# A change to a kernel

A Trainium2 kernel in raw Bass. Each change is traced through the code before it is run; then its result is given, and at the end why.

## The inputs

From the reference program:

~~~python
D_MODEL = 1024
BATCH = 1
SEQ = 128
DEPTH = 1
DEC_BATCH = 1
DEC_SEQ = 512
PAST_LEN = 128
GRID_W = 64
D_CONV = D_MODEL // 2
CONV_GROUPS = 8
CONV_WIDTH = 3
GLA_HEADS = 4
GLA_DV = (D_MODEL - D_CONV) // GLA_HEADS
GLA_DK = GLA_DV // 2
GLA_DK_TOT = GLA_HEADS * GLA_DK
GLA_DV_TOT = GLA_HEADS * GLA_DV
GLA_LOW_RANK = 16
GLA_TAU = 16.0
GLA_CHUNK = 64
N_EXPERTS = 16
EC_CAPACITY_FACTOR = 2
D_EXPERT = 1024
N_MOD = 6
EPS = 1e-6
SPLIT_SIZES = (D_CONV, D_CONV, D_CONV, GLA_DK_TOT, GLA_DK_TOT, GLA_DV_TOT, GLA_DV_TOT, 2 * GLA_LOW_RANK)
P_TOT = 3 * D_CONV + 2 * GLA_DK_TOT + 2 * GLA_DV_TOT + 2 * GLA_LOW_RANK
kernel_name = "hybrid_conv_gla_ec_moe_diffusion_step"
_drawn_inputs = setup_inputs
def setup_inputs(seed: int = 0) -> dict:
    key = jax.random.key(seed)
    ks = jax.random.split(key, 24)
    nrm = lambda k, shape, s: jax.random.normal(k, shape, jnp.float32) * s
    D = D_MODEL
    return {
        "x_prompt": nrm(ks[0], (BATCH, SEQ, D), 1.0),
        "x_sample": nrm(ks[1], (DEC_BATCH, DEC_SEQ, D), 1.0),
        "state_gla_fwd": nrm(ks[2], (DEC_BATCH, DEPTH, GLA_HEADS, GLA_DK, GLA_DV), 0.5),
        "state_gla_bwd": nrm(ks[3], (DEC_BATCH, DEPTH, GLA_HEADS, GLA_DK, GLA_DV), 0.5),
        "c": nrm(ks[4], (DEC_BATCH, D), 1.0),
        "c_ctx": nrm(ks[5], (D,), 1.0),
        "w_mod": nrm(ks[6], (DEPTH, D, N_MOD * D), 0.5 * D ** -0.5),
        "b_mod": nrm(ks[7], (DEPTH, N_MOD * D), 0.02),
        "g_norm1": 1.0 + nrm(ks[8], (DEPTH, D), 0.02),
        "g_norm2": 1.0 + nrm(ks[9], (DEPTH, D), 0.02),
        "w_in": nrm(ks[10], (DEPTH, D, P_TOT), D ** -0.5),
        "w_conv": nrm(ks[11], (DEPTH, CONV_WIDTH, D_CONV), CONV_WIDTH ** -0.5),
        "b_conv": nrm(ks[12], (DEPTH, D_CONV), 0.02),
        "w_a_up_f": nrm(ks[13], (DEPTH, GLA_LOW_RANK, GLA_DK_TOT), GLA_LOW_RANK ** -0.5),
        "b_a_f": 1.0 + nrm(ks[14], (DEPTH, GLA_DK_TOT), 0.5),
        "w_a_up_b": nrm(ks[15], (DEPTH, GLA_LOW_RANK, GLA_DK_TOT), GLA_LOW_RANK ** -0.5),
        "b_a_b": 1.0 + nrm(ks[16], (DEPTH, GLA_DK_TOT), 0.5),
        "g_gla_norm": 1.0 + nrm(ks[17], (DEPTH, GLA_HEADS, GLA_DV), 0.02),
        "w_out": nrm(ks[18], (DEPTH, D, D), D ** -0.5),
        "w_router": nrm(ks[19], (DEPTH, D, N_EXPERTS), D ** -0.5),
        "w_gate": nrm(ks[20], (DEPTH, N_EXPERTS, D, D_EXPERT), D ** -0.5),
        "w_up": nrm(ks[21], (DEPTH, N_EXPERTS, D, D_EXPERT), D ** -0.5),
        "w_down": nrm(ks[22], (DEPTH, N_EXPERTS, D_EXPERT, D), D_EXPERT ** -0.5),
        "g_final": 1.0 + nrm(ks[23], (D,), 0.02),
    }
def setup_inputs(seed=0):
    import zlib
    import numpy as np
    out = dict(_drawn_inputs(seed))
    spreads = {}
    factors = {'state_gla_fwd': 8.0,
     'state_gla_bwd': 8.0,
     'g_norm2': 7.779,
     'b_conv': 8.0,
     'g_gla_norm': 8.0,
     'g_final': 2.898}
    for name, (base, spread) in spreads.items():
        noise = np.random.default_rng([zlib.crc32(name.encode()), seed]).standard_normal(out[name].shape)
        drawn = base * np.exp(spread * noise) if base else spread * noise
        out[name] = __import__('jax').numpy.asarray(drawn.astype(out[name].dtype))
    for name, factor in factors.items():
        out[name] = (out[name] * factor).astype(out[name].dtype)
    return out
~~~

## The kernel

This version passes the check below. Parts that the changes do not touch are left out, as marked.

~~~python
from contextlib import ExitStack
import concourse.bass as bass
from concourse import mybir
F32 = mybir.dt.float32
F32R = mybir.dt.float32r
U32 = mybir.dt.uint32
I32 = mybir.dt.int32
ALU = mybir.AluOpType
ACT = mybir.ActivationFunctionType
AX = mybir.AxisListType
P = 128
D = 1024
KC = D // P
T_LAT, T_CTX = 512, 128
T = T_LAT + T_CTX
NT = T // P
# ... lines 17 to 19 left out
H, DK, DV = 4, 64, 128
C = 64
NCH, NCH_LAT = T // C, T_LAT // C
LR = 16
TAU = 16.0
E = 16
CAP_L, CAP_C = 2 * T_LAT // E, 2 * T_CTX // E
SLOTS = CAP_L + CAP_C
NMOD = 6
EPS = 1e-6
# ... lines 30 to 33 left out
RING_SLOTS = 8
SLOT = 4 * D * 4
RING = 229368 // 32 * 32 - RING_SLOTS * SLOT
A_X = WORK
A_CONST = A_X + 20480
A_G2B = A_CONST + 3680
A_GFIN = A_G2B + 8192
# ... lines 41 to 53 left out
W_HI = W_YT + 20480
W_XR = W_HI + 16384
B_XS = A_P2
B_XT = B_XS + 8192
B_G = B_XT + 6144
# ... lines 59 to 69 stand in the diff
    jobs += ["q0", "q1", "alow", "k0", "k1", "la0", "la1"]
    jobs += ["v0", "v1", "v2", "mod4", "v3", "v4", "ks0", "ks1", "modT4", "la2"]
# ... lines 72 to 85 left out
PLACES = [0, 1, 0, 1, 0, 1, 0, 0, 1, 1, 0, 0, 1, 1, 0, 0, 1, 1, 2, 3]
IN_COLS = {"xb": 0, "xc": 512, "xv": 1024, "qk": 1536, "v": 2048, "og": 2560}
# ... lines 88 to 96 left out
def job(name):
    return JOBS.index(name)
def build(nc, x_prompt, x_sample, s_fwd, s_bwd, c, c_ctx, w_mod, b_mod, g_norm1, g_norm2, w_in, w_conv, b_conv,
# ... lines 100 to 102 left out
    with ctx:
        def at(name, offset, shape, dt=F32):
            return nc.alloc_sbuf_tensor_at(name, shape, dt, offset=offset)
        def sem(name):
            return ctx.enter_context(nc.semaphore(name))
        const_next = [A_CONST]
        def small(name, shape, dt=F32):
            n = 4
            for s in shape[1:]:
                n *= s
            t = at(name, const_next[0], shape, dt)
            const_next[0] += (n + 31) // 32 * 32
            assert const_next[0] <= A_G2B
            return t
        x_sb = at("x_sb", A_X, [P, NT, D])
        ident = small("ident", [P, P])
# ... lines 119 to 121 left out
        scale2 = small("scale2", [P, KC, 2])
        eps_col = small("eps_col", [P, 1])
        one_col = small("one_col", [P, 1])
        rms = small("rms", [P, 6, NT])
        hrms = small("hrms", [P, 6, H])
# ... lines 127 to 133 stand in the diff
        gfin = at("gfin", A_GFIN, [P, D])
        hT = at("hT", R_HLO, [P, KC, T])
# ... lines 136 to 171 left out
        h2T = [at("h2T_0", A_GFIN, [P, KC, P]), at("h2T_1", RING + 4 * SLOT, [P, KC, P])]
        ring = [at(f"ring{i}", RING + i * SLOT, [P, 4, D]) for i in range(RING_SLOTS)]
        xs = at("xs", B_XS, [SLOTS, 2, D])
        xT = at("xT", B_XT, [P, 2, KC, 96])
        act_l = at("act_l", B_G, [P, 512])
# ... lines 177 to 188 stand in the diff
        topv_l = at("topv_l", RTK + 3072, [E, P])
        topv_c = at("topv_c", RTK + 3584, [E, P])
# ... lines 191 to 198 stand in the diff
            xr_ready hT_low hT_high raw_even raw_odd hT_hi_ready hT_ready whi_ready wlo_ready yThi_ready yTlo_ready alow_ready qk_first qk_second abs_ready min_ready softplus_ready cum_ready
            exp_b_ready exp_mb_ready dec_ready diff_ready exp_d_ready ks_ready ksT_ready v_sb_ready xc_ready
            u_ready conv_mid conv_ready ya_ready og_act og_ready kv_ready state_step att_ready o_sq o_norm
# ... lines 202 to 209 stand in the diff
         exp_b_ready, exp_mb_ready, dec_ready, diff_ready, exp_d_ready, ks_ready, ksT_ready, v_sb_ready, xc_ready,
         u_ready, conv_mid, conv_ready, ya_ready, og_act, og_ready, kv_ready, state_step, att_ready, o_sq,
# ... lines 212 to 220 stand in the diff
        xs_full = [sem(f"xs_full{i}") for i in range(2)]
        hn_out = [sem(f"hn_out{i}") for i in range(2)]
        read_by = {"prm": [(param_ready, 1)], "alow": [(alow_ready, 1)], "pT": [(probsT_ready, 1)]}
# ... lines 224 to 250 left out
        def vec(t):
            return 0 if t < NT - 1 else 1
        def rounded(unit):
            return wo_hi[int(unit[2])] if unit[:2] == "wo" else w_hi
        def tile(t):
            return slice(t * P, (t + 1) * P)
# ... lines 257 to 262 left out
        def result(eng, name):
            eng.wait_ge(job_done, job(name) + 1)
            return pairs[job(name) % 4]
        def halves(ap):
# ... lines 267 to 285 stand in the diff
            def load_unit(n):
                name = UNITS[n]
                place, turns = unit_place(name)
                if turns:
                    last = max(i for i in range(n) if PLACES[i] == place)
                    sp.wait_ge(job_done, job(last_job(UNITS[last])) + 1)
                if name.startswith("mod"):
                    src = w_mod[0, :, 512 * int(name[3:]):512 * (int(name[3:]) + 1)]
                elif name.startswith("wo"):
                    src = w_out[0, :, 512 * int(name[2:]):512 * (int(name[2:]) + 1)]
                else:
                    src = w_in[0, :, IN_COLS[name]:IN_COLS[name] + 512]
                sp.dma_start(p1w[place][:, :, :], src.rearrange("(k p) n -> p k n", p=P)).then_inc(p1_full[place], 16)
            sp.dma_start(param_rows[R_C:R_C + KC, :], c[0].rearrange("(r p) -> r p", p=P)).then_inc(prm_in, 16)
            sp.dma_start(param_rows[R_C + KC:R_C + 2 * KC, :], c_ctx.rearrange("(r p) -> r p", p=P)).then_inc(prm_in, 16)
            sp.dma_start(param_rows[R_GLA:R_GLA + H, :], g_gla_norm[0]).then_inc(prm_in, 16)
            sp.dma_start(param_rows[R_BA:R_BA + H, 0:DK], b_a_f[0].rearrange("(h d) -> h d", d=DK)).then_inc(prm_in, 16)
            sp.dma_start(param_rows[R_BA:R_BA + H, DK:P], b_a_b[0].rearrange("(h d) -> h d", d=DK)).then_inc(prm_in, 16)
            load_unit(0)
            for t in range(NT):
                src = x_sample[0, tile(t), :] if t < NT - 1 else x_prompt[0]
                sp.dma_start(x_sb[:, t, :], src).then_inc(x_in[t], 16)
# ... lines 308 to 312 left out
            sp.wait_ge(decay_zero, 1)
# ... lines 314 to 318 left out
            sp.dma_start(w_router_sb[:, :, :], w_router[0].rearrange("(k p) n -> p k n", p=P)).then_inc(tail_in, 16)
# ... lines 320 to 322 left out
            sp.dma_start(states[0:DK, 0, :, :], s_fwd[0, 0].rearrange("h d v -> d h v")).then_inc(st_in, 16)
            sp.dma_start(states[DK:P, NCH_LAT - 1, :, :], s_bwd[0, 0].rearrange("h d v -> d h v")).then_inc(st_in, 16)
            for n in range(UNITS.index("wo0"), len(UNITS) - 2):
                load_unit(n)
            sp.wait_ge(fin_state, 1)
            sp.dma_start(new_f[0, 0].rearrange("h d v -> d h v"), final_state[0:DK, :, :]).then_inc(state_out, 16)
            sp.dma_start(new_b[0, 0].rearrange("h d v -> d h v"), final_state[DK:P, :, :]).then_inc(state_out, 16)
            def load_expert(e, k):
                for u in range(6):
                    half = u // 2 if u < 4 else u - 4
                    w = (w_gate, w_up)[u % 2] if u < 4 else w_down
                    n = 6 * k + u
                    if n >= RING_SLOTS:
                        if u < 2:
                            sp.wait_ge(d_used, 2 * e - 3 + u)
                        else:
                            sp.wait_ge(gu_used, 2 * e - 1 + (u - 2) // 2)
                    elif n == 0:
                        sp.wait_ge(yb_ready, NT)
                        load_unit(len(UNITS) - 2)
                        load_unit(len(UNITS) - 1)
                        sp.wait_ge(job_done, job("mod10") + 1)
                    elif n == 1:
                        sp.wait_ge(job_done, job("wo4") + 1)
                    elif n == P1_SLOTS[3]:
                        sp.wait_ge(job_done, job("mod11") + 1)
                    elif n == 4:
                        sp.wait_ge(job_done, job("lg3") + 1)
                    elif n == 6:
                        sp.wait_ge(xs_full[0], 16)
                    elif n == 7:
                        sp.wait_ge(state_out, 32)
                        sp.wait_ge(idx_ready, 2)
                    rows = slice(half * 512, (half + 1) * 512)
# ... lines 357 to 365 stand in the diff
            steps = [0]
            def link(ins):
# ... lines 368 to 374 left out
            g.affine_select(out=ident[:, :], in_=ident[:, :], compare_op=ALU.not_equal, fill=1.0, base=0,
                            pattern=[[-1, P]], channel_multiplier=1).then_inc(const_ready, 1)
# ... lines 377 to 382 left out
            link(g.affine_select(out=keep_f[:, :], in_=keep_f[:, :], compare_op=ALU.is_ge, fill=0.0, base=0,
                                 pattern=[[1, P]], channel_multiplier=-1))
# ... lines 385 to 387 left out
            link(g.affine_select(out=keep_b[:, :], in_=keep_b[:, :], compare_op=ALU.is_ge, fill=0.0, base=0,
                                 pattern=[[-1, P]], channel_multiplier=1))
            g.memset(keep_b[C:P, 0:C], 0.0).then_inc(mask_ready, 1)
            pool.wait_ge(mask_ready, 4)
            pool.wait_ge(job_done, job("og3") + 1)
# ... lines 393 to 410 stand in the diff
            steps = [0]
            def link(ins):
# ... lines 413 to 421 left out
            ):
                act.dma_start(param_rows[r0:r0 + src.shape[0], :], src).then_inc(prm_in, 16)
# ... lines 424 to 428 left out
            def mod_row(u):
                pp = result(act, f"mod{u}")
                if u >= 2:
                    act.wait_ge(job_done, job(f"modT{u - 2}") + 1)
                a.activation(mod_rows[:, u % 2, :], pp[:, 0:512], ACT.Copy).then_inc(modrow_ready, 1)
# ... lines 434 to 443 left out
            a.activation(rms[:, 2, :], rms[:, 1, :], ACT.Sqrt).then_inc(root_ready, 1)
# ... lines 445 to 565 left out
            for n in KV_ORDER:
# ... lines 567 to 569 left out
                src = pp[:, 0:512].rearrange("p (h n) -> p h n", h=H)
# ... lines 571 to 580 left out
            def o_square(t):
# ... lines 582 to 584 left out
                a.activation(norm_sq[:, :], pp[:, 0:512], ACT.Square).then_inc(o_sq, 1)
                act.wait_ge(o_mean, t + 1)
                a.activation(hrms[:, 2, :], hrms[:, 1, :], ACT.Sqrt).then_inc(o_root, 1)
            def mixed_hi(t):
                act.wait_ge(yb_ready, t + 1)
                act.wait_ge(ya_ready, CH)
                act.wait_ge(job_done, job("o4" if t < 2 else f"wo{t - 2}") + 1)
                a.activation(yT_hi[:, t % 2, :, :], yT[:, :, tile(t)], ACT.Copy).then_inc(yThi_ready, 1)
# ... lines 593 to 598 left out
            def second_norm(t):
# ... lines 600 to 602 left out
                a.activation(rms[:, 2, t:t + 1], rms[:, 1, t:t + 1], ACT.Sqrt).then_inc(root_ready, 1)
# ... lines 604 to 609 stand in the diff
                    act.wait_ge(job_done, job(f"lg{t - 2}") + 1)
                for k in range(KC // 2):
                    ins = a.activation(h2T[t % 2][:, k, :], pp[:, k * P:(k + 1) * P], ACT.Identity,
                                       bias=mod[:, 3 * KC + k, vec(t):vec(t) + 1],
                                       scale=scale2[:, k, vec(t):vec(t) + 1])
# ... lines 615 to 640 left out
            def expert(e, k):
                act.wait_ge(gul_done, e + 1)
                a.activation(act_l[:, :], gate_ps, ACT.Silu).then_inc(silu_lat, 1)
                act.wait_ge(gu_used, 2 * e + 2)
# ... lines 645 to 670 stand in the diff
            steps = [0]
# ... lines 672 to 677 left out
            def mean_square(cols, ready):
                v.tensor_scalar(rms[:, 1, cols], rms[:, 0, cols], 1.0 / D, EPS, ALU.mult, ALU.add).then_inc(ready, 1)
            def inverse_root(r, cols):
                link(v.reciprocal(r[:, 3, cols], r[:, 2, cols]))
                link(v.tensor_tensor(r[:, 4, cols], r[:, 3, cols], r[:, 3, cols], ALU.mult))
                link(v.tensor_tensor(r[:, 4, cols], r[:, 4, cols], r[:, 1, cols], ALU.mult))
                link(v.tensor_scalar(r[:, 4, cols], r[:, 4, cols], -0.5, 1.5, ALU.mult, ALU.add))
                link(v.tensor_tensor(r[:, 5, cols], r[:, 3, cols], r[:, 4, cols], ALU.mult))
# ... lines 686 to 688 left out
            def modulation(u):
                pp = result(dve, f"modT{u}")
                src = pp[:, 0:512].rearrange("p (j g r) -> p j r g", j=4, g=4)[:, :, 0:2, :]
                cols = slice(4 * u, 4 * u + 4)
                v.tensor_reduce(mod[:, cols, :], src, AX.X, ALU.add).then_inc(mod_sum, 1)
                dve.wait_ge(mod_sum, u + 1)
                v.tensor_tensor(mod[:, cols, :], mod[:, cols, :],
                                param[:, R_BMOD + 4 * u:R_BMOD + 4 * u + 4].unsqueeze(2).to_broadcast([P, 4, 2]),
                                ALU.add).then_inc(mod_ready, 1)
            def scales(dst, chunk, g_row, u):
                dve.wait_ge(mod_ready, u)
                v.scalar_tensor_tensor(out=dst[:, :, :], in0=mod[:, chunk:chunk + KC, :], scalar=1.0,
                                       in1=param[:, g_row:g_row + KC].unsqueeze(2).to_broadcast([P, KC, 2]),
                                       op0=ALU.add, op1=ALU.mult).then_inc(scale_ready, 1)
# ... lines 703 to 857 left out
            def state(n, d):
                rows = slice(0, DK) if d == 0 else slice(DK, P)
                m = n + 1 if d == 0 else n - 1
                last = (n == NCH - 1 and d == 0) or (n == NCH_LAT and d == 1)
                dst = final_state[rows] if last else states[rows, m]
# ... lines 863 to 947 left out
            for t in range(NT):
# ... lines 949 to 952 left out
                for half in range(2):
                    cols = slice(512 * half, 512 * half + 512)
# ... lines 955 to 977 left out
            dve.wait_ge(job_done, job("wo4") + 1)
            link(v.tensor_reduce(smax[:, 0, :], logits[:, :, :], AX.X, ALU.max))
            v.tensor_tensor(probs[:, :, :], logits[:, :, :], smax[:, 0, :].unsqueeze(2).to_broadcast([P, NT, E]),
                            ALU.subtract).then_inc(smax_ready, 1)
# ... lines 982 to 984 left out
            v.tensor_tensor(probs[:, :, :], probs[:, :, :], smax[:, 2, :].unsqueeze(2).to_broadcast([P, NT, E]),
                            ALU.mult).then_inc(probs_ready, 1)
            modulation(11)
            pp = result(dve, "pT")
            v.tensor_copy(probsT[:, :], pp[0:E, 0:T]).then_inc(probsT_ready, 1)
            dve.wait_ge(probsT_ready, 1)
            for lo, hi, cap, top_v, top_i in ((0, T_LAT, CAP_L, topv_l, topi_l), (T_LAT, T, CAP_C, topv_c, topi_c)):
                for r in range(cap // 8):
                    eight = slice(8 * r, 8 * r + 8)
                    link(v.max(top_v[:, eight], probsT[:, lo:hi]))
                    v.max_index(top_i[:, eight], top_v[:, eight], probsT[:, lo:hi])
                    if r < cap // 8 - 1:
                        link(v.match_replace(probsT[:, lo:hi], top_v[:, eight], probsT[:, lo:hi], -1.0))
            link(v.memset(selr[:, 4, SLOTS:], 0.0))
            v.tensor_copy(selr[:, 4, 0:CAP_L], topi_l[:, 0:CAP_L])
# ... lines 1000 to 1026 stand in the diff
                    "p b (k s) -> p b k s", s=SLOTS)[:, :, :, CAP_L:SLOTS]
                dst = xT[:, k % 2, :, CAP_L:SLOTS].rearrange("p (b k) s -> p b k s", b=2)
                by = lambda ap: ap.rearrange("p (b k) v -> p b k v", b=2).to_broadcast([P, 2, 4, CAP_C])
# ... lines 1030 to 1095 stand in the diff
            def unit_wait(name):
                place, turns = unit_place(name)
# ... lines 1098 to 1100 left out
            def end(ins, name):
                assert JOBS[done[0]] == name, (JOBS[done[0]], name)
                done[0] += 1
                ins.then_inc(job_done, 1)
# ... lines 1105 to 1131 left out
            def project(name, unit, j):
                pe.wait_ge(wlo_ready, SPLITS.index((unit, j)) + 1)
                lo = w_lo[unit_place(unit)[0]]
# ... lines 1135 to 1163 left out
            def values(t):
                lo = w_lo[unit_place("v")[0]]
                pp = claim(pe, f"v{t}")
                for s in range(2):
                    pe.wait_ge(wlo_ready, SPLITS.index(("v", 2 * s + 1)) + 1)
                    cols = slice(256 * s, 256 * s + 256)
# ... lines 1170 to 1341 left out
            def turn_tokens(e, k):
                pe.wait_ge(xs_full[k % 2], 16 * (e // 2 + 1))
                if k > 0:
                    pe.wait_ge(xT_lat, e)
                    pe.wait_ge(xT_ctx, 2 * e)
# ... lines 1347 to 1360 stand in the diff
                count = 16 * (n // RING_SLOTS + 1)
# ... lines 1362 to 1370 stand in the diff
                    pe.wait_ge(aT_ready, e)
                    pe.wait_ge(aTc_ready, e)
                for half in range(2):
                    wg, wu = weights(e, k, 2 * half), weights(e, k, 2 * half + 1)
                    for j in range(4):
                        kk = 4 * half + j
                        for ps, w in ((gate_ps, wg), (up_ps, wu)):
                            for n in range(2):
                                ins = mm(ps[64 * n:64 * n + 64, :], xt[:, kk, 0:CAP_L], w[:, j, n * 512:(n + 1) * 512],
# ... lines 1380 to 1392 stand in the diff
                        kk = 4 * half + j
                        for g in range(4):
                            n, w = g % 2, (wg, wu)[g // 2]
                            ins = mm(ctx_ps[32 * g:32 * g + 32, :], xt[:, kk, CAP_L:96], w[:, j, n * 512:(n + 1) * 512],
                                     start=kk == 0, stop=kk == KC - 1)
                        if half == 1 and j == 2:
                            pe.wait_ge(act_l_ready, e + 1)
                            for jl in range(4):
# ... lines 1401 to 1421 stand in the diff
                                ins.then_inc(dl_done, 1)
                        if fh == 0 and j == 1:
                            pe.wait_ge(act_c_ready, e + 1)
                            for jc in range(4):
                                ins = turn(ctx_ps[:, tile(jc)], act_c[:, tile(jc)], ident[:, :])
# ... lines 1427 to 1450 stand in the diff
_OUTS = [(1, T_CTX, D), (1, T_LAT, D), (1, 1, H, DK, DV), (1, 1, H, DK, DV)]
def kernel(**inputs):
# ... lines 1453 to 1466 left out
~~~

## The check

Each version is built for the chip and then run in the instruction-level simulator with its race detector on. The run must end, and the outputs must be finite and agree with the reference within bounds. A version can fail by a data race, a semaphore race, a deadlock, NaN or inf, wrong values, a read of memory that it has not written, or a refusal by the build. The simulator fills memory that was never written with NaN and refuses most reads of bytes that still belong to an earlier tile. The race detector takes semaphore waits and drains, with what follows from them, as order. Queue order serves between TensorE's matmuls and transposes, except in the row-tile case below; on another engine it does not order a compute instruction's write after an earlier compute instruction's read, whatever the distance. It also counts as data races, when nothing orders them, two engines on one PSUM bank and 32-partition quadrant, reads included; two matmuls from different row tiles of one tiling mode into one bank and quadrant; and two Pool instructions in which different Q7 cores both read or both write the same 16 partitions, the cores being counted from each operand's start partition. A wait on an engine's compute instruction covers its earlier compute instructions. Most reads of SBUF or PSUM bytes last written under another tensor's name are refused, padding included.

## Change 1, to the kernel above

~~~diff
--- before.py
+++ after.py
@@ -59,11 +59,17 @@
 B_GC = B_G + 2048
 B_AT = B_GC + 2048
 B_ATC = B_AT + 2048
-B_Y = B_ATC + 1024
-B_YH = B_Y + 8192
-B_OH = B_YH + 8192
-B_IOTA = B_OH + 5120
-assert B_IOTA + 2048 <= RING and W_XR + 8192 <= RING
+B_YL = B_ATC + 1024
+B_YC = B_YL + 4096
+B_XGL = B_YC + 2048
+B_XGC = B_XGL + 2048
+B_G2L = B_XGC + 1024
+B_G2C = B_G2L + 2048
+B_GFL = B_G2C + 1024
+B_GFC = B_GFL + 2048
+B_ADD = B_GFC + 1024
+assert B_ADD + 1024 <= RING and W_XR + 8192 <= RING
+PAD = 32
 def first_phase_jobs():
     jobs = ["prm", "mod0", "mod1", "modT0"] + [f"xT{t}" for t in range(NT)]
     jobs += ["mod2", "modT1", "modT2", "mod3", "modT3"]
@@ -127,7 +133,10 @@
         dec = small("dec", [P, H, NCH])
         smax = small("smax", [P, 3, NT])
         gather_idx = small("gather_idx", [P, E], U32)
-        pair_cols = small("pair_cols", [P, 8, E // 2])
+        row_l = small("row_l", [P, E], U32)
+        row_c = small("row_c", [P, E], U32)
+        gain = small("gain", [P, 2, E])
+        last = small("last", [P, 6, 2])
         logits = small("logits", [P, NT, E])
         w_router_sb = small("w_router_sb", [P, KC, E])
         gate2b = at("gate2b", A_G2B, [P, 2, D])
@@ -177,12 +186,16 @@
         act_c = at("act_c", B_GC, [P, 512])
         aT = at("aT", B_AT, [P, 4, P])
         aTc = at("aTc", B_ATC, [P, 4, 64])
-        y_f = at("y_f", B_Y, [P, 2, 2, 512])
-        y_lo = at("y_lo", B_Y, [P, 2, 2, 512], F32R)
-        y_hi = at("y_hi", B_YH, [P, 2, 2, 512], F32R)
-        oh_l = at("oh_l", B_OH, [P, 2, 512], F32R)
-        oh_c = at("oh_c", B_OH + 4096, [P, 2, P], F32R)
-        iota_f = at("iota_f", B_IOTA, [P, 512])
+        y_l = at("y_l", B_YL, [P, 2, 512])
+        y_c = at("y_c", B_YC, [P, 2, 256])
+        left_l = at("left_l", B_XGL, [P, 512])
+        left_c = at("left_c", B_XGC, [P, 256])
+        gate_l = at("gate_l", B_G2L, [P, 512])
+        gate_c = at("gate_c", B_G2C, [P, 256])
+        gfin_l = at("gfin_l", B_GFL, [P, 512])
+        gfin_c = at("gfin_c", B_GFC, [P, 256])
+        add_l = at("add_l", B_ADD, [P, P])
+        add_c = at("add_c", B_ADD + 512, [P, P])
         RTK = RING + 7 * SLOT
         probs = at("probs", RTK, [P, NT, E])
         probsT = at("probsT", RTK + 512, [E, T])
@@ -191,8 +204,11 @@
         topi_l = at("topi_l", RTK + 4096, [E, P], U32)
         topi_c = at("topi_c", RTK + 4608, [E, P], U32)
         selr = at("selr", RTK + 5120, [E, 5, P])
+        pad_rows = at("pad_rows", RTK + 7680, [E, P])
         hn = nc.dram_tensor("hn", [T, D], F32, kind="Internal").ap()
-        square_out = at("square_out", RING, [P, 2, D])
+        sum_l = nc.dram_tensor("sum_l", [T_LAT, D], F32, kind="Internal").ap()
+        sum_c = nc.dram_tensor("sum_c", [T_CTX + PAD, D], F32, kind="Internal").ap()
+        xs_square = at("xs_square", RING + (6 * (E - 1) + 6) % RING_SLOTS * SLOT, [P, 2, D])
         pairs = [ctx.enter_context(nc.psum_tensor(f"pair{i}", [P, 2 * 512], F32)) for i in range(4)]
         names = """job_done prm_in tail_in st_in const_ready mask_ready param_ready silu_ready o_sum o_mean o_root
             silu_zero decay_zero modrow_ready mod_sum mod_ready scale_ready ss_ready mean_ready root_ready
@@ -202,8 +218,9 @@
             yb_ready g1_ready g2_ready wo_half wo_read x2_ready h2_low h2_high lg_ready exp_ready
             smax_ready probs_ready probsT_ready selr_ready idx_ready state_out fin_state dve_chain act_chain
             pool_chain gu_used dl_done d_used xTp_done xT_lat xT_ctx xT_zero gul_done silu_lat silu_ctx act_l_ready
-            act_c_ready aTp_l aTp_c aT_ready aTc_ready y_read yhi_ready ylo_ready oh_ready sc_done sc_added
-            fss_ready fmean_ready froot_ready gfin_in fin_ready fin_out iota_ready""".split()
+            act_c_ready aTp_l aTp_c aT_ready aTc_ready yl_ready yc_ready yl_added yc_added sums_in
+            sums_back left_in last_ready last_sq last_sum last_mean last_root last_out tables_ready pad_ready
+            fss_ready fmean_ready froot_ready gfin_in fin_ready fin_out""".split()
         (job_done, prm_in, tail_in, st_in, const_ready, mask_ready, param_ready, silu_ready, o_sum, o_mean, o_root,
          silu_zero, decay_zero, modrow_ready, mod_sum, mod_ready, scale_ready, ss_ready, mean_ready, root_ready,
          xr_ready, hT_low, hT_high, raw_even, raw_odd, hT_hi_ready, hT_ready, whi_ready, wlo_ready, yThi_ready, yTlo_ready, alow_ready, qk_first, qk_second, abs_ready, min_ready, softplus_ready, cum_ready,
@@ -212,9 +229,9 @@
          o_norm, yb_ready, g1_ready, g2_ready, wo_half, wo_read, x2_ready, h2_low, h2_high, lg_ready,
          exp_ready, smax_ready, probs_ready, probsT_ready, selr_ready, idx_ready, state_out, fin_state, dve_chain,
          act_chain, pool_chain, gu_used, dl_done, d_used, xTp_done, xT_lat, xT_ctx, xT_zero, gul_done, silu_lat, silu_ctx,
-         act_l_ready, act_c_ready, aTp_l, aTp_c, aT_ready, aTc_ready, y_read, yhi_ready, ylo_ready, oh_ready,
-         sc_done, sc_added, fss_ready, fmean_ready, froot_ready, gfin_in, fin_ready, fin_out,
-         iota_ready) = [sem(n) for n in names]
+         act_l_ready, act_c_ready, aTp_l, aTp_c, aT_ready, aTc_ready, yl_ready, yc_ready, yl_added, yc_added, sums_in,
+         sums_back, left_in, last_ready, last_sq, last_sum, last_mean, last_root, last_out, tables_ready, pad_ready,
+         fss_ready, fmean_ready, froot_ready, gfin_in, fin_ready, fin_out) = [sem(n) for n in names]
         x_in = [sem(f"x_in{t}") for t in range(NT)]
         p1_full = [sem(f"p1_full{i}") for i in range(4)]
         w_full = [sem(f"w_full{i}") for i in range(RING_SLOTS)]
@@ -267,19 +284,13 @@
             return ap.rearrange("p (s n) -> p s n", s=2)[:, :, 0:HALF]
         def split(ap):
             return ap.rearrange("p (s n) -> p s n", s=2)
-        def body_loop(eng, expert):
-            for e in range(E):
-                expert(e, e)
         gate_ps, up_ps = pairs[0][:, 0:512], pairs[0][:, 512:1024]
         ctx_ps, sc_ps = pairs[1][:, 0:512], pairs[1][:, 512:1024]
         y_ps = [pairs[3][:, 0:512], pairs[3][:, 512:1024]]
-        sc_banks = [sc_ps, y_ps[0], y_ps[1]]
-        SC = 2 * NT
+        rows_l, rows_c = (r.rearrange("t (b n) -> (t b) n", b=b) for r, b in ((sum_l, 2), (sum_c, 4)))
         def xT_ps(kk):
             o = kk // 4 * 512 + kk % 4 * SLOTS
             return pairs[2][:, o:o + SLOTS]
-        FINAL_GROUPS = ((0, 3), (3, NT))
-        LAST_OF_GROUP = [hi - 1 for _, hi in FINAL_GROUPS]
         block = ctx.enter_context(nc.Block())
         @block.sync
         def _(sp):
@@ -357,9 +368,20 @@
                     src = w[0, e, rows, :]
                     sp.dma_start(ring[n % RING_SLOTS][:, :, :], src.rearrange("(k p) n -> p k n", p=P)
                                  ).then_inc(w_full[n % RING_SLOTS], 16)
-            body_loop(sp, load_expert)
+            for e in range(E - 1):
+                load_expert(e, e)
             sp.dma_start(gfin[:, :], g_final.partition_broadcast(P)).then_inc(gfin_in, 16)
+            load_expert(E - 1, E - 1)
+            sp.wait_ge(yl_added, 16 * (E - 1))
+            sp.wait_ge(yc_added, 16 * (E - 1))
+            for t in range(NT):
+                sp.dma_start(x_sb[:, t, :], sum_l[tile(t), :] if t < NT - 1 else sum_c[0:P, :]).then_inc(sums_back, 16)
+            for t in range(NT):
+                sp.wait_ge(fin_ready, t + 1)
+                dst = y_sample[0, tile(t), :] if t < NT - 1 else y_prompt[0]
+                sp.dma_start(dst, x_sb[:, t, :]).then_inc(fin_out, 16)
             sp.wait_ge(fin_out, 16 * NT)
+            sp.wait_ge(last_out, 32)
         @block.gpsimd
         def _(pool):
             g = nc.gpsimd
@@ -393,18 +415,52 @@
             for b in range(2):
                 g.memset(att_sb[b][:, :, :, :], 0.0).then_inc(mask_ready, 1)
             pool.wait_ge(mask_ready, 6)
+            pool.wait_ge(job_done, job("wo4") + 1)
+            pool.wait_ge(state_out, 32)
+            g.iota(pad_rows[:, :].rearrange("e (b s) -> e b s", s=32), pattern=[[1, 4], [4, 32]], base=4 * (T_CTX - CAP_C) + 4 * CAP_C,
+                   channel_multiplier=0, allow_small_or_imprecise_dtypes=True).then_inc(pad_ready, 1)
             pool.wait_ge(idx_ready, 1)
             pool.wait_ge(hn_out[0], 48)
             pool.wait_ge(hn_out[1], 32)
-            for e in range(E):
+            def gather(e):
                 if e >= 2:
                     pool.wait_ge(xTp_done, e - 1)
                 g.indirect_dma_start(xs[:, e % 2, :], None, hn[:, :],
                                      bass.IndirectOffsetOnAxis(ap=gather_idx[0:SLOTS, e:e + 1], axis=0)
                                      ).then_inc(xs_full[e % 2], 16)
-                if e == 1:
-                    g.iota(iota_f[:, :], pattern=[[1, 512]], base=0, channel_multiplier=0,
-                           allow_small_or_imprecise_dtypes=True).then_inc(iota_ready, 1)
+            def add_rows(e):
+                pool.wait_ge(yl_ready, e + 1)
+                if e:
+                    pool.wait_ge(yl_added, 16 * e)
+                g.indirect_dma_start(rows_l, bass.IndirectOffsetOnAxis(ap=row_l[:, e:e + 1], axis=0), y_l[:, e % 2, :], None,
+                                     compute_op=ALU.add).then_inc(yl_added, 16)
+                pool.wait_ge(yc_ready, e + 1)
+                if e:
+                    pool.wait_ge(yc_added, 16 * e)
+                g.indirect_dma_start(rows_c, bass.IndirectOffsetOnAxis(ap=row_c[:, e:e + 1], axis=0), y_c[:, e % 2, :], None,
+                                     compute_op=ALU.add).then_inc(yc_added, 16)
+            gather(0)
+            gather(1)
+            pool.wait_ge(idx_ready, 2)
+            pool.wait_ge(sums_in, 16 * (NT + 1))
+            for e in range(E - 1):
+                if e + 2 < E:
+                    gather(e + 2)
+                add_rows(e)
+            pool.wait_ge(yl_added, 16 * (E - 1))
+            pool.wait_ge(yc_added, 16 * (E - 1))
+            g.indirect_dma_start(left_l[:, :], None, rows_l,
+                                 bass.IndirectOffsetOnAxis(ap=row_l[:, E - 1:E], axis=0)).then_inc(left_in, 16)
+            g.indirect_dma_start(left_c[:, :], None, rows_c,
+                                 bass.IndirectOffsetOnAxis(ap=row_c[:, E - 1:E], axis=0)).then_inc(left_in, 16)
+            pool.wait_ge(fin_out, 16 * NT)
+            pool.wait_ge(last_ready, 2)
+            g.indirect_dma_start(y_sample[0].rearrange("t (b n) -> (t b) n", b=2),
+                                 bass.IndirectOffsetOnAxis(ap=row_l[:, E - 1:E], axis=0), y_l[:, (E - 1) % 2, :], None
+                                 ).then_inc(last_out, 16)
+            g.indirect_dma_start(y_prompt[0].rearrange("t (b n) -> (t b) n", b=4),
+                                 bass.IndirectOffsetOnAxis(ap=row_c[:, E - 1:E], axis=0), y_c[:, (E - 1) % 2, :], None,
+                                 bounds_check=4 * T_CTX - 1, oob_is_err=False).then_inc(last_out, 16)
         @block.scalar
         def _(act):
             a = nc.scalar
@@ -604,6 +660,9 @@
             def store_rows(t):
                 act.wait_ge(xr_ready, NT + t + 1)
                 act.dma_start(hn[tile(t), :], xr[:, t % 2, :]).then_inc(hn_out[t % 2], 16)
+                act.dma_start(sum_l[tile(t), :] if t < NT - 1 else sum_c[0:P, :], x_sb[:, t, :]).then_inc(sums_in, 16)
+                if t == NT - 1:
+                    act.dma_start(sum_c[P:P + PAD, :], x_sb[0:PAD, t, :]).then_inc(sums_in, 16)
             def h2_turn(t):
                 pp = result(act, f"x2T{t}")
                 if t >= 2:
@@ -645,26 +704,23 @@
                 a.activation(act_c[64:P, :], ctx_ps[0:64, :], ACT.Silu).then_inc(silu_ctx, 1)
                 if k < E - 1:
                     tokens(e + 1, k + 1)
-                if k % 2 == 1:
-                    for kind in range(2):
-                        act.wait_ge(y_read, 4 * e + 2 + 2 * kind)
-                        a.activation(y_hi[:, kind, :, :], y_f[:, kind, :, :], ACT.Copy).then_inc(yhi_ready, 1)
+                if e == E - 1:
+                    for t in range(NT):
+                        act.wait_ge(sums_back, 16 * (t + 1))
+                        if t >= 2:
+                            act.wait_ge(fss_ready, t - 1)
+                        a.activation(xs_square[:, t % 2, :], x_sb[:, t, :], ACT.Square, accum_out=rms[:, 0, t:t + 1]
+                                     ).then_inc(fss_ready, 1)
+                    act.wait_ge(fmean_ready, 1)
+                    a.activation(rms[:, 2, :], rms[:, 1, :], ACT.Sqrt).then_inc(froot_ready, 1)
             tokens(0, 0)
-            body_loop(act, expert)
-            for t in range(NT):
-                act.wait_ge(sc_added, SC * (E // 2 - 1) + 2 * t + 2)
-                if t >= 2:
-                    act.wait_ge(fss_ready, t - 1)
-                a.activation(square_out[:, t % 2, :], x_sb[:, t, :], ACT.Square, accum_out=rms[:, 0, t:t + 1]
-                             ).then_inc(fss_ready, 1)
-                if t in LAST_OF_GROUP:
-                    cols = slice(*FINAL_GROUPS[LAST_OF_GROUP.index(t)])
-                    act.wait_ge(fmean_ready, LAST_OF_GROUP.index(t) + 1)
-                    a.activation(rms[:, 2, cols], rms[:, 1, cols], ACT.Sqrt).then_inc(froot_ready, 1)
-            for t in range(NT):
-                act.wait_ge(fin_ready, t + 1)
-                dst = y_sample[0, tile(t), :] if t < NT - 1 else y_prompt[0]
-                act.dma_start(dst, x_sb[:, t, :]).then_inc(fin_out, 16)
+            for e in range(E):
+                expert(e, e)
+            act.wait_ge(last_ready, 1)
+            a.activation(left_l[:, :], y_l[:, (E - 1) % 2, :], ACT.Square, accum_out=last[:, 0, 0:1])
+            a.activation(left_c[:, :], y_c[:, (E - 1) % 2, :], ACT.Square, accum_out=last[:, 0, 1:2]).then_inc(last_sq, 1)
+            act.wait_ge(last_mean, 1)
+            a.activation(last[:, 2, :], last[:, 1, :], ACT.Sqrt).then_inc(last_root, 1)
         @block.vector
         def _(dve):
             v = nc.vector
@@ -1000,27 +1056,22 @@
             v.tensor_scalar(selr[:, 4, CAP_L:SLOTS], topi_c[:, 0:CAP_C], float(T_LAT), None, ALU.add
                             ).then_inc(selr_ready, 1)
             four = lambda ap: ap.rearrange("e (b s) -> e b s", s=32)
-            v.memset(selr[:, 0:2, :], 0.0)
-            v.memset(selr[:, 2, :], -1.0)
+            dve.wait_ge(pad_ready, 1)
+            v.tensor_copy(selr[:, 2, :], pad_rows[:, :])
             link(v.memset(selr[:, 3, :], 0.0))
             pp = result(dve, "ixT")
             v.tensor_copy(gather_idx[0:SLOTS, :], pp[0:SLOTS, 0:E]).then_inc(idx_ready, 1)
             for b in range(2):
-                v.tensor_copy(selr[:, 0, b * CAP_L:(b + 1) * CAP_L], topi_l[:, 0:CAP_L])
+                v.tensor_scalar(selr[:, 0, b * CAP_L:(b + 1) * CAP_L], topi_l[:, 0:CAP_L], 2.0, float(b), ALU.mult, ALU.add)
                 v.tensor_copy(selr[:, 1, b * CAP_L:(b + 1) * CAP_L], topv_l[:, 0:CAP_L])
-            v.tensor_copy(four(selr[:, 2, :])[:, :, 0:CAP_C],
-                          topi_c[:, 0:CAP_C].unsqueeze(1).to_broadcast([E, 4, CAP_C]))
+            for b in range(4):
+                v.tensor_scalar(selr[:, 2, 32 * b:32 * b + CAP_C], topi_c[:, 0:CAP_C], 4.0, float(b), ALU.mult, ALU.add)
             v.tensor_copy(four(selr[:, 3, :])[:, :, 0:CAP_C],
                           topv_c[:, 0:CAP_C].unsqueeze(1).to_broadcast([E, 4, CAP_C])).then_inc(selr_ready, 1)
             pp = result(dve, "pcT")
-            src = pp[:, 0:4 * E].rearrange("p (q n two) -> p q n two", q=4, two=2)
-            dst = pair_cols[:, :, :].rearrange("p (q o) n -> p q o n", o=2)
-            v.tensor_copy(dst[0:64, :, 0, :], src[0:64, :, :, 0])
-            v.tensor_copy(dst[0:64, :, 1, :], src[0:64, :, :, 1])
-            v.tensor_copy(dst[64:P, :, 0, :], src[64:P, :, :, 1])
-            v.tensor_copy(dst[64:P, :, 1, :], src[64:P, :, :, 0]).then_inc(idx_ready, 1)
-            def col(q, o, pair):
-                return pair_cols[:, 2 * q + o, pair:pair + 1]
+            v.tensor_copy(row_l[:, :], pp[:, 0:E])
+            v.tensor_copy(row_c[:, :], pp[:, 2 * E:3 * E]).then_inc(idx_ready, 1)
+            v.tensor_copy(gain[:, :, :], pp[:, 0:4 * E].rearrange("p (q o e) -> p q o e", q=2, o=2)[:, :, 1, :])
             def tokens(e, k):
                 dve.wait_ge(xT_lat, e + 1)
                 src = pairs[2][:, :].rearrange("p (b n) -> p b n", b=2)[:, :, 0:4 * SLOTS].rearrange(
@@ -1030,66 +1081,76 @@
                 v.tensor_tensor(dst, src, by(scale2[:, :, 1:2]), ALU.mult).then_inc(xT_ctx, 1)
                 dve.wait_ge(xT_ctx, 2 * e + 1)
                 v.tensor_tensor(dst, dst, by(mod[:, 3 * KC:4 * KC, 1:2]), ALU.add).then_inc(xT_ctx, 1)
-            def add_back(base, n):
-                t, half = n // 2, n % 2
-                cols = slice(half * 512, (half + 1) * 512)
-                dve.wait_ge(sc_done, base + n + 1)
-                v.tensor_tensor(x_sb[:, t, cols], x_sb[:, t, cols], sc_banks[n % 3], ALU.add).then_inc(sc_added, 1)
+            def scaled(e, kind):
+                y, ps, row = ((y_l, y_ps[0], gate_l), (y_c, y_ps[1][:, 0:256], gate_c))[kind]
+                return v.scalar_tensor_tensor(out=y[:, e % 2, :], in0=ps, scalar=gain[:, kind, e:e + 1], in1=row[:, :],
+                                              op0=ALU.mult, op1=ALU.mult)
             def expert(e, k):
-                q = k % 2
-                if q == 0 and k > 0:
-                    for n in range(6):
-                        add_back(5 * e - SC, n)
                 dve.wait_ge(silu_lat, e + 1)
                 v.tensor_tensor(act_l[:, :], act_l[:, :], up_ps, ALU.mult).then_inc(act_l_ready, 1)
-                if q == 0 and k > 0:
-                    for n in range(6, 8):
-                        add_back(5 * e - SC, n)
                 dve.wait_ge(aTp_l, e + 1)
                 v.tensor_copy(aT[:, :, :], gate_ps.rearrange("p (j n) -> p j n", j=4)).then_inc(aT_ready, 1)
                 dve.wait_ge(silu_ctx, e + 1)
                 v.tensor_tensor(act_c[0:64, :], act_c[64:P, :], ctx_ps[64:P, :], ALU.mult).then_inc(act_c_ready, 1)
-                if q == 0 and k > 0:
-                    for n in range(8, SC):
-                        add_back(5 * e - SC, n)
                 dve.wait_ge(aTp_c, e + 1)
                 v.tensor_copy(aTc[:, :, :], ctx_ps.rearrange("p (j n) -> p j n", j=4)[:, :, 0:64]).then_inc(aTc_ready, 1)
                 if k < E - 1:
                     tokens(e + 1, k + 1)
-                pair = k // 2
-                if q == 0:
-                    dve.wait_ge(iota_ready, 1)
-                    for o in range(2):
-                        v.tensor_scalar(oh_l[:, o, :], iota_f[:, :], col(0, o, pair), None, ALU.is_equal)
-                        ins = v.tensor_scalar(oh_c[:, o, :], iota_f[:, 0:P], col(2, o, pair), None, ALU.is_equal)
-                    ins.then_inc(oh_ready, 1)
-                for kind in range(2):
-                    dve.wait_ge(*((dl_done, e + 1) if kind == 0 else (d_used, 2 * e + 2)))
-                    for half in range(2):
-                        r = 64 * (half ^ q)
-                        v.scalar_tensor_tensor(out=y_f[r:r + 64, kind, half, :], in0=y_ps[kind][r:r + 64, :],
-                                               scalar=col(2 * kind + 1, half, pair)[r:r + 64],
-                                               in1=gate2b[r:r + 64, kind, half * 512:(half + 1) * 512],
-                                               op0=ALU.mult, op1=ALU.mult).then_inc(y_read, 1)
-                    if q == 1:
-                        dve.wait_ge(yhi_ready, 2 * pair + kind + 1)
-                        v.tensor_tensor(y_lo[:, kind, :, :], y_f[:, kind, :, :], y_hi[:, kind, :, :].bitcast(F32),
-                                        ALU.subtract).then_inc(ylo_ready, 1)
+                else:
+                    finish_rows()
+                dve.wait_ge(dl_done, e + 1)
+                if 2 <= e < E - 1:
+                    dve.wait_ge(yl_added, 16 * (e - 1))
+                scaled(e, 0).then_inc(yl_ready, 1)
+                dve.wait_ge(d_used, 2 * e + 2)
+                if 2 <= e < E - 1:
+                    dve.wait_ge(yc_added, 16 * (e - 1))
+                scaled(e, 1).then_inc(yc_ready, 1)
+            def finish_rows():
+                dve.wait_ge(fss_ready, NT)
+                mean_square(slice(0, NT), fmean_ready)
+                dve.wait_ge(froot_ready, 1)
+                inverse_root(rms, slice(0, NT))
+                dve.wait_ge(gfin_in, 16)
+                for t in range(NT):
+                    v.scalar_tensor_tensor(out=x_sb[:, t, :], in0=x_sb[:, t, :], scalar=rms[:, 5, t:t + 1],
+                                           in1=gfin[:, :], op0=ALU.mult, op1=ALU.mult).then_inc(fin_ready, 1)
+            def spread(dst_l, dst_c, row):
+                for b in range(2):
+                    v.tensor_copy(dst_l[64 * b:64 * b + 64, :], row(0)[64 * b:64 * b + 64, 512 * b:512 * b + 512])
+                for b in range(4):
+                    ins = v.tensor_copy(dst_c[32 * b:32 * b + 32, :], row(1)[32 * b:32 * b + 32, 256 * b:256 * b + 256])
+                return ins
             dve.wait_ge(g2_ready, 2)
             v.memset(xT[:, :, :, SLOTS:96], 0.0).then_inc(xT_zero, 1)
             tokens(0, 0)
-            body_loop(dve, expert)
-            for n in range(SC):
-                add_back(SC * (E // 2 - 1), n)
-            dve.wait_ge(gfin_in, 16)
-            for i, (lo, hi) in enumerate(FINAL_GROUPS):
-                dve.wait_ge(fss_ready, hi)
-                mean_square(slice(lo, hi), fmean_ready)
-                dve.wait_ge(froot_ready, i + 1)
-                inverse_root(rms, slice(lo, hi))
-                for t in range(lo, hi):
-                    v.scalar_tensor_tensor(out=x_sb[:, t, :], in0=x_sb[:, t, :], scalar=rms[:, 5, t:t + 1],
-                                           in1=gfin[:, :], op0=ALU.mult, op1=ALU.mult).then_inc(fin_ready, 1)
+            for b in range(2):
+                v.tensor_copy(add_l[64 * b:64 * b + 64, :].rearrange("p (c n) -> p c n", c=2),
+                              ident[64 * b:64 * b + 64, 64 * b:64 * b + 64].unsqueeze(1).to_broadcast([64, 2, 64]))
+            for b in range(4):
+                v.tensor_copy(add_c[32 * b:32 * b + 32, :].rearrange("p (c n) -> p c n", c=4),
+                              ident[32 * b:32 * b + 32, 32 * b:32 * b + 32].unsqueeze(1).to_broadcast([32, 4, 32]))
+            spread(gate_l, gate_c, lambda kind: gate2b[:, kind, :]).then_inc(tables_ready, 1)
+            dve.wait_ge(tables_ready, 1)
+            for e in range(E):
+                if e == E - 1:
+                    dve.wait_ge(gfin_in, 16)
+                    spread(gfin_l, gfin_c, lambda kind: gfin).then_inc(tables_ready, 1)
+                expert(e, e)
+            dve.wait_ge(left_in, 32)
+            dve.wait_ge(yl_ready, E)
+            v.tensor_tensor(y_l[:, (E - 1) % 2, :], y_l[:, (E - 1) % 2, :], left_l[:, :], ALU.add)
+            dve.wait_ge(yc_ready, E)
+            v.tensor_tensor(y_c[:, (E - 1) % 2, :], y_c[:, (E - 1) % 2, :], left_c[:, :], ALU.add).then_inc(last_ready, 1)
+            dve.wait_ge(last_sum, 1)
+            v.tensor_scalar(last[:, 1, :], sc_ps[:, 0:4:3], 1.0 / D, EPS, ALU.mult, ALU.add).then_inc(last_mean, 1)
+            dve.wait_ge(last_root, 1)
+            inverse_root(last, slice(0, 2))
+            dve.wait_ge(tables_ready, 2)
+            for kind, (y, row) in enumerate(((y_l, gfin_l), (y_c, gfin_c))):
+                ins = v.scalar_tensor_tensor(out=y[:, (E - 1) % 2, :], in0=y[:, (E - 1) % 2, :],
+                                             scalar=last[:, 5, kind:kind + 1], in1=row[:, :], op0=ALU.mult, op1=ALU.mult)
+            ins.then_inc(last_ready, 1)
         @block.tensor
         def _(pe):
             mm, turn = nc.tensor.matmul, nc.tensor.transpose
@@ -1347,14 +1408,6 @@
                 for kk in range(KC):
                     ins = turn(xT_ps(kk), xs[:, k % 2, tile(kk)], ident[0:SLOTS, 0:SLOTS])
                 ins.then_inc(xTp_done, 1)
-            def scatter(base, n):
-                t, half = n // 2, n % 2
-                kind = vec(t)
-                if n >= 3:
-                    pe.wait_ge(sc_added, base + n - 2)
-                oh = oh_l[:, half, tile(t)] if kind == 0 else oh_c[:, half, :]
-                mm(sc_banks[n % 3], oh, y_hi[:, kind, half, :], start=True, stop=False)
-                mm(sc_banks[n % 3], oh, y_lo[:, kind, half, :], start=False, stop=True).then_inc(sc_done, 1)
             def weights(e, k, u):
                 n = 6 * k + u
                 slot = n % RING_SLOTS
@@ -1362,9 +1415,6 @@
                 pe.wait_ge(w_full[slot], count)
                 return ring[slot]
             def expert(e, k):
-                q = k % 2
-                add = q == 0 and k > 0
-                base = 5 * e - SC
                 xt = xT[:, k % 2]
                 pe.wait_ge(xT_lat, e + 1)
                 if k > 0:
@@ -1380,13 +1430,6 @@
                                          start=kk == 0, stop=kk == KC - 1)
                     if half == 1:
                         ins.then_inc(gul_done, 1)
-                    if add:
-                        if half == 0:
-                            pe.wait_ge(ylo_ready, e)
-                            pe.wait_ge(oh_ready, base // SC + 1)
-                            pe.wait_ge(y_read, 4 * e)
-                        for n in ((0, 1, 2), (6, 7))[half]:
-                            scatter(base, n)
                     if half == 0:
                         pe.wait_ge(xT_ctx, 2 * e + 2)
                     for j in range(4):
@@ -1401,21 +1444,17 @@
                                 turned = turn(gate_ps[:, tile(jl)], act_l[:, tile(jl)], ident[:, :])
                             turned.then_inc(aTp_l, 1)
                     ins.then_inc(gu_used, 1)
-                    if add:
-                        for n in ((3, 4, 5), (8, 9))[half]:
-                            scatter(base, n)
                 if k < E - 1:
                     turn_tokens(e + 1, k + 1)
                 pe.wait_ge(aT_ready, e + 1)
                 if k > 0:
-                    pe.wait_ge(y_read, 4 * e)
-                if add:
-                    pe.wait_ge(sc_added, base + 8)
+                    pe.wait_ge(yl_ready, e)
+                    pe.wait_ge(yc_ready, e)
                 for fh in range(2):
                     wd = weights(e, k, 4 + fh)
                     for j in range(4):
                         for n in range(2):
-                            r = 64 * (n ^ q)
+                            r = 64 * n
                             ins = mm(y_ps[0][r:r + 64, :], aT[:, j, 64 * fh:64 * fh + 64], wd[:, j, n * 512:(n + 1) * 512],
                                      start=fh == 0 and j == 0, stop=fh == 1 and j == 3)
                             if fh == 1 and j == 3 and n == 1:
@@ -1427,24 +1466,19 @@
                             ins.then_inc(aTp_c, 1)
                     if fh == 0:
                         pe.wait_ge(aTc_ready, e + 1)
-                        if add:
-                            pe.wait_ge(sc_added, base + SC)
                     for j in range(4):
-                        for n in range(2):
-                            r = 64 * (n ^ q) + 32 * (j % 2)
-                            ins = mm(y_ps[1][r:r + 32, :], aTc[:, j, 32 * fh:32 * fh + 32],
-                                     wd[:, j, n * 512:(n + 1) * 512], start=fh == 0 and j < 2, stop=fh == 1 and j >= 2)
+                        for b in range(4):
+                            ins = mm(y_ps[1][32 * b:32 * b + 32, 0:256], aTc[:, j, 32 * fh:32 * fh + 32],
+                                     wd[:, j, 256 * b:256 * b + 256], start=fh == 0 and j == 0, stop=fh == 1 and j == 3)
                     ins.then_inc(d_used, 1)
             pe.wait_ge(xT_zero, 1)
             turn_tokens(0, 0)
-            body_loop(pe, expert)
-            pe.wait_ge(ylo_ready, E - 1)
-            for n in range(SC):
-                if n == 2:
-                    pe.wait_ge(y_read, 4 * E)
-                if n == 8:
-                    pe.wait_ge(ylo_ready, E)
-                scatter(SC * (E // 2 - 1), n)
+            for e in range(E):
+                expert(e, e)
+            pe.wait_ge(tables_ready, 1)
+            pe.wait_ge(last_sq, 1)
+            mm(sc_ps[:, 0:2], add_l[:, :], last[:, 0, :], start=True, stop=True)
+            mm(sc_ps[:, 2:4], add_c[:, :], last[:, 0, :], start=True, stop=True).then_inc(last_sum, 1)
 _INS = ["x_prompt", "x_sample", "state_gla_fwd", "state_gla_bwd", "c", "c_ctx", "w_mod", "b_mod", "g_norm1", "g_norm2",
         "w_in", "w_conv", "b_conv", "w_a_up_f", "b_a_f", "w_a_up_b", "b_a_b", "g_gla_norm", "w_out", "w_router",
         "w_gate", "w_up", "w_down", "g_final"]
~~~

### Trace

**Step 1. Hunks in order.**
1. Addresses: `B_YL` to `B_ADD` replace `B_Y`, `B_YH`, `B_OH`, `B_IOTA`; `PAD = 32`.
2. Small tensors: `pair_cols` goes; `row_l`, `row_c`, `gain`, `last` come.
3. Tensors `y_l`, `y_c`, `left_*`, `gate_*`, `gfin_*`, `add_*`, `pad_rows`, `xs_square`; DRAM `sum_l`, `sum_c`.
4. Semaphores: the scatter ones go; `yl_*`, `yc_*`, `sums_in`, `sums_back`, `left_in`, `last_*`, `tables_ready`, `pad_ready` come.
5. Sync: `gfin` loads earlier; `x_sb` is reloaded from the sums; the final stores move here.
6. Pool: pad `iota`, gathers, accumulating scatters, left gathers, last scatters.
7. Scalar: `store_rows` also writes the sums; expert 15 squares the rows; tail squares.
8. Vector: index building, `scaled`, `finish_rows`, `spread`, tail.
9. Tensor: scatter matmuls go; new context down projection in `y_ps[1]`; two tail matmuls in `sc_ps`.

**Step 2. Space.** The new expert buffers take 4096+2048+2048+1024+2048+1024+2048+1024+1024 = 16384 bytes, against 23552 before, so the `RING` assert holds. The small tensors change by 64+64+128+64-256 = +64 bytes. The printed small tensors come to 2304 bytes out of 3680; lines 119 to 121 are left out, so this total cannot be formed. `pad_rows` covers RTK+7680 to RTK+8192, just after `selr` (2560 bytes from 5120) and inside the 16384-byte slot.

**Step 3. Are the row indices right?** `rows_l` has 1024 rows of 512, row 2t+b. `selr[:, 0]` gets `topi_l * 2 + b` at columns 64b to 64b+63, all 128 columns. `rows_c` has 160*4 = 640 rows. Pads are 512+b+4s; after the real 16 are overwritten, s = 16..31 gives 576 to 639, in bounds and unique. The skill's DMA page warns that repeated destinations within one accumulating scatter lose addends; distinct top-k tokens and distinct pads avoid it. The last context scatter has `bounds_check=4 * T_CTX - 1` = 511, so real rows land and pads are dropped.

**Step 4. Is selection data ordered?** `pad_rows` waits for `wo4` and `state_out` 32, and Vector waits `pad_ready`. `link(v.memset(selr[:, 3, :], 0.0))` separates the pad copy from later partial overwrites. Sync waits `idx_ready` 2 before loading slot 7, after all `selr` uses. The `gain` copy comes after that increment and reads the `pcT` pair: could PE overwrite it? PE waits `xT_zero` 1, on a later Vector instruction, so the read is covered. The gain values are blocks 1 and 3 of `pp`, as the rearrange with `[:, :, 1, :]` selects.

**Step 5. Down projection.** Latent output half n goes to partitions 64n, K = 128, one row tile. Context block b goes to 32b with columns 256b, N = 256; start at fh=0,j=0 and stop at fh=1,j=3, one quadrant each. `aTc` columns 16..31 of a half come from the zeroed token columns, so pads add zero. PE waits `yl_ready` and `yc_ready` e before overwriting either bank.

**Step 6. y buffers and accumulations.** At e=0, `add_rows(0)` waits `yl_ready` 1 and issues. At e=1 Pool waits `yl_added` 16 first. At e=7 Vector waits `yl_added` 96, which means adds 0..5 finished; slot 1 was last read by add 5. At e=15 the guard is skipped, but `finish_rows` waits `fss_ready` 5, which descends from Sync's `yl_added` 240. No two accumulates into one sum overlap, so each threshold has one meaning.

**Step 7. Cycle at the end?** Sync issues all expert 15 loads using `gu_used` up to 30, then waits adds 0..14. Add 14 needs only Vector's expert 14. Scalar then squares during expert 15, Vector finishes rows, then scales expert 15. PE reaches its down projection from `aT_ready` and `aTc_ready`, given before `finish_rows`. Gather e+2 is issued before `add_rows(e)`, so token turning is fed. No cycle appears.

**Step 8. Sums initialisation.** `store_rows` issues five tile DMAs and one pad DMA on `sums_in`. Pool waits `16 * (NT + 1)` = 96, the full total. No intermediate threshold is used, so in-flight sharing is harmless there.

**Step 9. The reload.** Sync runs

`sp.dma_start(x_sb[:, t, :], ...).then_inc(sums_back, 16)`

for t=0..4 with no wait between them. Five DMAs are in flight on one semaphore. Scalar runs `act.wait_ge(sums_back, 16 * (t + 1))` and at once squares `x_sb[:, t, :]`. Is threshold 16 tied to DMA 0? The skill's DMA page says increments come one per SDMA engine, completion is not FIFO per issuing engine, and two in-flight DMAs sharing a semaphore can meet a partial threshold early. For example, DMA 0 may contribute 15 and DMA 1 one, passing the t=0 wait while part of tile 0 is missing. At t=2, threshold 48 can be met by increments of tiles 3 and 4. Only t=4, threshold 80, is exact. The initial loads use `x_in[t]`, one semaphore per tile, whereas here no such separation exists. Nothing else orders the reads: `fss_ready` at t>=2 is Scalar's own. The suspicion stands: waits 16, 32, 48 and 64 can be met by different increments.

**Step 10. Other places.** `xs_square` is slot 96%8 = 0, last holding n=88, `w_down` of expert 14, finished before add 14. `left_in` 32 and `last_out` 32 are totals, and `fin_out` 80 is a total for Sync and Pool. Final scatters wait `fin_out`, so output overwrites are ordered. `left_l` is overwritten by Scalar only after `last_ready` 1. The tail matmuls put latent sums in column 0 and context sums in column 3, read by `0:4:3`; the second start clears bits, not data. `add_l`, `add_c` repeat identity blocks and sum matching rows. `last` is written before each read through `last_sq`, `last_mean`, `last_root`. `gfin` is waited on before `spread`.

**Step 11. Weighing.** Index arithmetic, accumulation order and the tail close. The one fault is `sums_back`: intermediate waits over five concurrent DMAs. It yields both an ambiguous wait and an unordered read of `x_sb`; the first thing wrong is the wait itself. It does not depend on data. The forecast is a semaphore race at the first `sums_back` waits, with a data race on `x_sb` as the other possible label.

Verdict before the run: it fails with a semaphore race (chance of passing: 14 in 100).

### Result

The version failed with a semaphore race.

~~~text
SemaphoreRace: Activation (I-1346) waits for semaphore $199 sums_back >= 16, which can be met by SP (I-409) (incremented it to 16) and also by SP (I-413) (incremented it to 80): on hardware the wait may pass after either.
~~~

## Trying a fix

Step 9 found this fault. The message matches it: Activation's wait for `sums_back >= 16` can be met by SP I-409, counted to 16, or I-413, the fifth reload, counted to 80. Each reload needs its own count; `x_in[t]` supplies one per tile, at 32.

~~~diff
--- before.py
+++ after.py
@@ -220,5 +220,5 @@
             pool_chain gu_used dl_done d_used xTp_done xT_lat xT_ctx xT_zero gul_done silu_lat silu_ctx act_l_ready
             act_c_ready aTp_l aTp_c aT_ready aTc_ready yl_ready yc_ready yl_added yc_added sums_in
-            sums_back left_in last_ready last_sq last_sum last_mean last_root last_out tables_ready pad_ready
+            left_in last_ready last_sq last_sum last_mean last_root last_out tables_ready pad_ready
             fss_ready fmean_ready froot_ready gfin_in fin_ready fin_out""".split()
         (job_done, prm_in, tail_in, st_in, const_ready, mask_ready, param_ready, silu_ready, o_sum, o_mean, o_root,
@@ -231,5 +231,5 @@
          act_chain, pool_chain, gu_used, dl_done, d_used, xTp_done, xT_lat, xT_ctx, xT_zero, gul_done, silu_lat, silu_ctx,
          act_l_ready, act_c_ready, aTp_l, aTp_c, aT_ready, aTc_ready, yl_ready, yc_ready, yl_added, yc_added, sums_in,
-         sums_back, left_in, last_ready, last_sq, last_sum, last_mean, last_root, last_out, tables_ready, pad_ready,
+         left_in, last_ready, last_sq, last_sum, last_mean, last_root, last_out, tables_ready, pad_ready,
          fss_ready, fmean_ready, froot_ready, gfin_in, fin_ready, fin_out) = [sem(n) for n in names]
         x_in = [sem(f"x_in{t}") for t in range(NT)]
@@ -376,5 +376,5 @@
             sp.wait_ge(yc_added, 16 * (E - 1))
             for t in range(NT):
-                sp.dma_start(x_sb[:, t, :], sum_l[tile(t), :] if t < NT - 1 else sum_c[0:P, :]).then_inc(sums_back, 16)
+                sp.dma_start(x_sb[:, t, :], sum_l[tile(t), :] if t < NT - 1 else sum_c[0:P, :]).then_inc(x_in[t], 16)
             for t in range(NT):
                 sp.wait_ge(fin_ready, t + 1)
@@ -707,5 +707,5 @@
                 if e == E - 1:
                     for t in range(NT):
-                        act.wait_ge(sums_back, 16 * (t + 1))
+                        act.wait_ge(x_in[t], 32)
                         if t >= 2:
                             act.wait_ge(fss_ready, t - 1)
~~~

Each tile's wait for 32 now counts its initial load and its own reload, so no other tile can fill it. The reload follows the added expert rows, hence the first load and its readers; early waits for 16 stay unambiguous. No semaphore is added. The risk is a left-out use of `x_in` at another count, or a fault in the new tail that the race hid. The other new DMA waits use totals or serial increments, so passing is likely. Chance of passing: 82 in 100.

The patched version passed the check.

The run confirms that waits on `x_in[t]` for 32 close the race and that nothing behind it fails; the patched version was not run on a chip. It cures the fault: the five reloads and the tile-by-tile squaring still overlap, and nothing is given up. That the earlier waits on `x_in` stay unambiguous rested on left-out lines; the run bears it out. No other printed place needs the mend.

## Why change 1 failed

The rule is in the Trainium skill's DMA page: completion is not FIFO per issuing engine, so a wait that is to pick out one in-flight slot needs that slot's own semaphore. Before the change no DMA refilled `x_sb` here: Vector added into it, and Scalar waited on `sc_added`, which Vector alone raised. By that page a chip is exposed too: Scalar could square rows from before the expert sums and spoil `rms`. Such a chip run was not made.

The trace in hindsight. The forecast was right, by the right cause, and Step 9 decided it. One of its examples is short: the reloads of tiles 3 and 4 alone give at most 32, so a count of 48 also needs 16 from other tiles. The ambiguity stands.

Step 6 holds on recount: at e=7 the guard is 16*6 = 96, which covers adds 0 to 5, and slot 1 was last read by add 5. Step 2's 16384, 23552 and +64 also hold, as does Step 3's 576 to 639.

Step 2 left the small-tensor total open because of omitted lines; the patched version, with the same allocations, settles that the build accepts it. Step 11's second label, a data race on `x_sb`, goes with the same waits and does not show in the patched version.

To carry over. When several DMAs that may be in flight together raise one semaphore, check each wait on it whose count does not already follow from the engine's earlier waits: every increment that the wait does not count must be ordered after the wait, or after the increments that it counts. Such a wait for less than the total of the DMAs in flight does not meet this; wait for that total, order the later DMAs in that way, or give each DMA its own semaphore.
